# A change to a kernel

A Trainium2 kernel in raw Bass. Each change is traced through the code before it is run; then its result is given, and at the end why.

## The inputs

From the reference program:

~~~python
D_MODEL = 1024
BATCH = 1
SEQ = 1024
DEPTH = 2
CHUNK = 64
N_A_LAYERS = DEPTH // 2
N_B_LAYERS = DEPTH - N_A_LAYERS
SSM_GROUP = 16
N_GROUPS = D_MODEL // SSM_GROUP
SSM_STATE = 64
DT_MIN = 1e-3
DT_MAX = 1e-1
N_HEADS = 8
HEAD_DIM = 64
V_DIM = 2 * HEAD_DIM
ROT_DIM = HEAD_DIM // 4
ROPE_THETA = 500000.0
Q_BLOCK = 128
LAMBDA_INIT_STD = 0.1
FFN_HIDDEN = ((8 * D_MODEL + 3 * 256 - 1) // (3 * 256)) * 256
EPS = 1e-6
kernel_name = "s5_then_shared_kv_diff_attention_trunk"
~~~

The reference program's inputs, by name, type and shape:

~~~text
x: float32 [1, 1024, 1024]
norm_mix_g: float32 [2, 1024]
norm_ffn_g: float32 [2, 1024]
ffn_w1: float32 [2, 1024, 2816]
ffn_w3: float32 [2, 1024, 2816]
ffn_w2: float32 [2, 2816, 1024]
ssm_lam_re: float32 [1, 64, 64]
ssm_lam_im: float32 [1, 64, 64]
ssm_log_dt: float32 [1, 64]
ssm_b_re: float32 [1, 64, 64, 16]
ssm_b_im: float32 [1, 64, 64, 16]
ssm_c_re: float32 [1, 64, 16, 64]
ssm_c_im: float32 [1, 64, 16, 64]
ssm_d: float32 [1, 1024]
ssm_w_glu: float32 [1, 1024, 2048]
kv_norm_g: float32 [1024]
w_kv: float32 [1024, 2048]
attn_w_q: float32 [1, 1024, 1024]
attn_lq1: float32 [1, 64]
attn_lk1: float32 [1, 64]
attn_lq2: float32 [1, 64]
attn_lk2: float32 [1, 64]
attn_subln_g: float32 [1, 128]
attn_w_o: float32 [1, 1024, 1024]
final_norm_g: float32 [1024]
~~~

## The kernel

This version passes the check below. Parts that the changes do not touch are left out, as marked.

~~~python
import math
from contextlib import ExitStack
import concourse.bass as bass
import numpy as np
from concourse import mybir
F32 = mybir.dt.float32
F32R = mybir.dt.float32r
ALU = mybir.AluOpType
ACT = mybir.ActivationFunctionType
AX = mybir.AxisListType
P = 128
L = 1024
D = 1024
KT = D // P
# ... lines 15 to 17 left out
NC = L // T
# ... lines 19 to 24 left out
NH = 8
VD = 128
EPS = 1e-6
# ... lines 28 to 33 left out
def trunk(nc, a, out):
    base = (nc.sbuf_base + 31) // 32 * 32
    def sb(name, shape, kb, dt=F32):
        return nc.alloc_sbuf_tensor_at(name, shape, dt, offset=base + int(kb * 1024))
    ident = sb("ident", [P, P], 0)
# ... lines 39 to 46 stand in the diff
    ms = sb("ms", [P, 8], 3.03125)
    rt = sb("rt", [P, 8], 3.0625)
    rs = sb("rs", [P, 8], 3.09375)
    mx = sb("mx", [P, 16], 3.125)
    nb = sb("nb", [P, 16], 3.1875)
    es = sb("es", [P, 16], 3.25)
    er = sb("er", [P, 16], 3.3125)
    ec = sb("ec", [P, 8], 3.375)
    h = sb("h", [P, KT, L], 4)
    x_hi = sb("x_hi", [P, KT, L], 36, F32R)
    x_lo = sb("x_lo", [P, KT, L], 68, F32R)
    wa = [sb("wa_hi", [P, KT, 256], 100, F32R), sb("wa_lo", [P, KT, 256], 108, F32R)]
    wb = [sb("wb_hi", [P, KT, 256], 116, F32R), sb("wb_lo", [P, KT, 256], 124, F32R)]
    wc = [sb("wc_hi", [P, 2, D], 132, F32R), sb("wc_lo", [P, 2, D], 140, F32R)]
    raw_a = sb("raw_a", [P, KT, 256], 148)
    raw_b = sb("raw_b", [P, KT, 256], 156)
# ... lines 63 to 84 stand in the diff
    cr = sb("cr", [P, HP, T + 1, CH], 52)
    cn = sb("cn", [P, HP, T + 1, CH], 61)
# ... lines 87 to 95 left out
    ident4 = sb("ident4", [32, P], 171.5)
# ... lines 97 to 108 left out
    part = sb("part", [P, 4, NC], 32)
# ... lines 110 to 120 stand in the diff
        consts_in, params_in, h_in = sem("consts_in"), sem("params_in"), sem("h_in")
        bc_in = sem("bc_in")
        u_in = [sem(f"u_in{k}") for k in range(4)]
        sq_done, part_done, ssq_done, rms_pe, rms_ms, rms_rt, rms_rs = map(
            sem, "sq_done part_done ssq_done rms_pe rms_ms rms_rt rms_rs".split())
        u_done, u_pool = sem("u_done"), sem("u_pool")
        dve, act, pool = sem("dve_steps"), sem("act_steps"), sem("pool_steps")
        prm_exp, prm_arg, prm_sin, prm_done = map(sem, "prm_exp prm_arg prm_sin prm_done".split())
        w_hi, w_scaled = sem("w_hi_done"), sem("w_scaled")
        w_tab, c_tab, dd_done = sem("w_tab"), sem("c_tab"), sem("dd_done")
        s5_full, s5_act, s5_dve = sem("s5_full"), sem("s5_act"), sem("s5_dve")
        scan_done, z_hi = sem("scan_done"), sem("z_hi_done")
        a_in, b_in, c_in = sem("a_loaded"), sem("b_loaded"), sem("c_loaded")
        a_rdy, b_rdy, c_rdy = sem("a_split"), sem("b_split"), sem("c_split")
        tile, act_ev, dve_ev = sem("tile_done"), sem("act_evacuated"), sem("dve_evacuated")
        sig_done, h_add = sem("sig_done"), sem("h_added")
# ... lines 137 to 150 stand in the diff
        out_done = [sem("out_done0"), sem("out_done1")]
# ... lines 152 to 160 left out
        def s5_batches(eng, want, body):
            for n, (kind, hf, k) in enumerate(kinds):
                if (kind, hf) in want:
# ... lines 164 to 178 stand in the diff
                sp.dma_start(u[:, 16 * k:16 * k + 16, :], a["x_u"][:, 16 * k:16 * k + 16, :])\
                    .then_inc(u_in[k], 16)
            for t, name in ((b_raw[0], "ssm_b_re"), (b_raw[1], "ssm_b_im"), (c_raw[0], "ssm_c_re"),
                            (c_raw[1], "ssm_c_im"), (g_b, "g_b"), (d_two, "d_two"),
                            (g_two, "g_two")):
                sp.dma_start(t[:], a[name]).then_inc(bc_in, 16)
# ... lines 185 to 200 left out
            def ffn(layer, n0):
# ... lines 202 to 204 left out
                with sp.Fori(1, FP) as i:
                    load(raw_a, chunk(f"w1_{layer}", i), a_in, a_rdy, i + n0)
                    load(raw_b, chunk(f"w3_{layer}", i), b_in, b_rdy, i + n0)
                    load(raw_c, chunk(f"w2_{layer}", i), c_in, c_rdy, i + layer * FP)
# ... lines 209 to 245 stand in the diff
            ffn(1, N_F1)
            for k in range(KT):
                sp.wait_ge(nf, 24 + k + 1)
                sp.dma_start(out[:, k, :], tmp[k % 2][:, :]).then_inc(out_done[k % 2], 16)
            sp.wait_ge(out_done[0], 16 * KT // 2)
            sp.wait_ge(out_done[1], 16 * KT // 2)
        @block.gpsimd
        def _(pl):
            steps = [0]
            def step(ins):
                steps[0] += 1
                ins.then_inc(pool, 1)
                pl.wait_ge(pool, steps[0])
# ... lines 259 to 264 left out
            for hf in range(2):
# ... lines 266 to 281 left out
                for n in range(2):
                    b = b_raw[n][:, half, :].unsqueeze(2).to_broadcast([P, HP, 4, CH])
# ... lines 284 to 307 stand in the diff
            def ffn(layer, n0, t0, free, hi0):
                ab(n0, free, hi0)
                def c_chunk(i, hi):
                    for x in range(2):
                        split(raw_c, wc, x, c_in, i + layer * FP, c_rdy, i * 12 + (t0 + 1), hi + x,
                              rows=True)
                with pl.Fori(0, FP - 1) as i:
                    c_chunk(i, i * 6 + (hi0 + 4))
                    ab(i + (n0 + 1), [i * 12 + (t0 + 1 + k) for k in range(4)], i * 6 + (hi0 + 6))
# ... lines 317 to 347 stand in the diff
        def two(n):
            return ps[:, 2 * n:2 * n + 2, :]
        def wide(t):
            return t.rearrange("p (b c) -> p b c", b=2)
        PT_USES = [(q, k0, min(4, q + 1 - k0)) for q in range(8) for k0 in range(0, q + 1, 4)]
        def pt_of(q):
            return [n for n, use in enumerate(PT_USES) if use[0] == q]
        def h_ready(m, k):
            return ((h_add, KT), (dve_ev, D_KVQ - 8 + k + 1), (dve_ev, D_WO + k + 1),
# ... lines 357 to 363 stand in the diff
                b = n % 8
# ... lines 365 to 427 left out
            def product(slot, w, wcols, x, ks=range(KT), rows=None):
                for k in ks:
                    if rows is not None:
                        pe.wait_ge(nlo, rows + k + 1)
                    for n, (wn, xn) in enumerate(((0, 0), (0, 1), (1, 0))):
                        for c in range(2):
                            ins = pe.matmul(ps[:, 2 * slot + c, :], w[wn][:, k, wcols],
                                            x[xn][:, k, 512 * c:512 * c + 512],
                                            start=(k == ks[0] and n == 0), stop=(k == ks[-1] and n == 2))
                ins.then_inc(tile, 1)
# ... lines 438 to 457 left out
            def spread(o, b, col, done):
                for t in range(KT):
                    ins = pe.matmul(o[:, b + t // 4, P * (t % 4):P * (t % 4) + P],
                                    col[:, t:t + 1].to_broadcast([P, P]), ident[:, :],
                                    start=True, stop=True)
                ins.then_inc(done, 1)
            def ffn(layer, n0, d0, a0, rows):
# ... lines 465 to 470 left out
                def body(i, last):
# ... lines 472 to 483 left out
                    for n in range(8):
# ... lines 485 to 489 left out
                        else:
                            pe.wait_ge(dve_ev, i * 10 + (d0 + (1, 0, 2, 0, 3, 4, 5, 6)[n]))
# ... lines 492 to 495 left out
                body(FP - 1, True)
# ... lines 497 to 538 stand in the diff
                for n in pt_of(q):
# ... lines 540 to 590 stand in the diff
                    pe.wait_ge(ready, 2 * (N_WO + i) + n % 2 + 1)
                    if i:
                        pe.wait_ge(dve_ev, D_WO + n + 1)
# ... lines 594 to 597 left out
            for t in range(KT):
                ins = pe.matmul(ps[:, 7, t:t + 1], tmp[2][:, P * t:P * t + P], ones[:, :],
# ... lines 600 to 604 left out
        def _(ac):
            steps = [0]
            def step(ins):
                steps[0] += 1
                ins.then_inc(act, 1)
                ac.wait_ge(act, steps[0])
# ... lines 611 to 688 left out
                def high(x, n):
                    ac.wait_ge(dve_ev, n)
                    ac.activation(hid[0][:, x, :], tmp[2][:, :], ACT.Copy).then_inc(hid_h, 1)
# ... lines 692 to 700 left out
                body(FP - 1, True)
# ... lines 702 to 727 stand in the diff
            def turned_p(i, q):
                for n in pt_of(q):
                    _, k0, cnt = PT_USES[n]
                    c0 = P * (q % 2)
                    ac.wait_ge(pt_tr, i * 12 + (n + 1))
                    ac.activation(pt_hi[:, k0:k0 + cnt, c0:c0 + P],
                                  ps[:, 4 + n % 2, 0:P * cnt].rearrange("p (k c) -> p k c", c=P),
# ... lines 735 to 768 stand in the diff
        @block.vector
        def _(ve):
            steps = [0]
            def step(ins, wait=True):
                steps[0] += 1
                ins.then_inc(dve, 1)
                if wait:
                    ve.wait_ge(dve, steps[0])
# ... lines 777 to 788 left out
            ts(p(8), p(8), PI_F, -PI_F, ALU.min, ALU.max).then_inc(prm_arg, 1)
            step(tt(p(16), p(0), p(0), ALU.mult), False)
# ... lines 791 to 797 stand in the diff
            ve.wait_ge(prm_exp, 2)
# ... lines 799 to 944 left out
                def low(k):
                    ve.wait_ge(nhi, KT * m + k + 1)
                    tt(x_lo[:, k, :], tmp[k % 2][:, :], x_hi[:, k, :], ALU.subtract).then_inc(nlo, 1)
# ... lines 948 to 973 left out
                body(FP - 1, True)
# ... lines 975 to 1003 stand in the diff
                    flat = ps[:, 2 * s:2 * s + 2, :].rearrange("p b c -> p (b c)")
                    ve.wait_ge(sc, i * 16 + (n + 1))
                    ve.memset(flat[0:64, ext - 64:ext], NEG).then_inc(masked, 1)
                    ve.wait_ge(masked, i * 16 + (n + 1))
# ... lines 1008 to 1023 stand in the diff
                    _, k0, cnt = PT_USES[n]
                    c0 = P * (q % 2)
                    ve.wait_ge(pth, i * 12 + (n + 1))
                    if q % 2 == 0 and k0 == 0:
                        ve.memset(pt_hi[:, q + 1, 0:P].bitcast(F32), 0.0)
                        ve.memset(pt_lo[:, q + 1, 0:P].bitcast(F32), 0.0)
# ... lines 1030 to 1065 stand in the diff
                tt(hk, hk, two(k % 4), ALU.add).then_inc(dve_ev, 1)
            norm(2, 3)
            run_ffn(1, T_F1, D_F1, A_F1)
            norm(3, 4)
def kernel(**inputs):
# ... lines 1071 to 1080 left out
    x = i["x"][0]
    lr, li = states(i["ssm_lam_re"][0]), states(i["ssm_lam_im"][0])
# ... lines 1083 to 1090 stand in the diff
        "ident4": np.tile(np.eye(32, dtype=np.float32), (1, 4)),
        "same_j": np.kron(np.eye(T), np.ones((CH, CH))).astype(np.float32),
        "ones": np.ones((P, 1), np.float32),
# ... lines 1094 to 1100 stand in the diff
        "x_u": x.reshape(NC, T, NG, CH).transpose(1, 3, 2, 0).reshape(P, NG, NC),
# ... lines 1102 to 1127 left out
~~~

## The check

Each version is built for the chip and then run in the instruction-level simulator with its race detector on. The run must end, and the outputs must be finite and agree with the reference within bounds. A version can fail by a data race, a semaphore race, a deadlock, NaN or inf, wrong values, a read of memory that it has not written, or a refusal by the build. The simulator fills memory that was never written with NaN and refuses most reads of bytes that still belong to an earlier tile.

## Change 1, to the kernel above

~~~diff
--- before.py
+++ after.py
@@ -39,8 +39,6 @@
     ones = sb("ones", [P, 1], 0.5)
     gains = sb("gains", [P, 5, KT], 0.53125)
     subg = sb("subg", [P, 1], 0.75)
-    cos_t = sb("cos_t", [P, KT, 8], 1)
-    sin_t = sb("sin_t", [P, KT, 8], 1.25)
     lamv = sb("lamv", [P, 4, 64], 1.5)
     lamp = sb("lamp", [P, 2, 64], 2.5)
     lams = sb("lams", [P, 4], 3)
@@ -63,22 +61,28 @@
     raw_c = sb("raw_c", [P, 2, D], 164)
     hid = [sb("hid_hi", [P, 2, L], 172, F32R), sb("hid_lo", [P, 2, L], 180, F32R)]
     tmp = [sb("tmp0", [P, L], 188), sb("tmp1", [P, L], 192), sb("tmp2", [P, L], 196)]
-    stg = [sb("stg_a", [P, KT, 256], 172), sb("stg_b", [P, KT, 256], 180)]
-    rtmp = [sb(f"rope{n}", [P, KT, 4, 8], 188 + n) for n in range(4)]
-    E = [[sb(f"e{s}{q}", [P, L], 100 + 8 * s + 4 * q) for q in range(2)] for s in range(2)]
-    kst = sb("kst", [P, 2, L], 116, F32R)
-    q_hi = sb("q_hi", [P, 2, L], 124, F32R)
-    q_lo = sb("q_lo", [P, 2, L], 132, F32R)
-    v_hi = sb("v_hi", [P, KT, VD], 140, F32R)
-    v_lo = sb("v_lo", [P, KT, VD], 144, F32R)
-    kraw = sb("kraw", [P, KT, 2, 2, 64], 188)
-    qraw = sb("qraw", [P, KT, 2, 2, 64], 148)
-    vraw = sb("vraw", [P, KT, VD], 156)
-    pt_hi = sb("pt_hi", [P, KT, 256], 160, F32R)
-    pt_lo = sb("pt_lo", [P, KT, 256], 168, F32R)
-    otf = sb("otf", [P, L], 176)
-    osq = sb("osq", [P, L], 180)
-    onf = sb("onf", [P, L], 184)
+    cos_t = sb("cos_t", [P, L], 132)
+    sin_t = sb("sin_t", [P, L], 136)
+    xk = [sb("xk0", [P, L], 140), sb("xk1", [P, L], 144)]
+    stg = [sb("stg_a", [P, KT, 256], 164), sb("stg_b", [P, KT, 256], 196)]
+    rk_hi = [sb("rk_hi0", [P, L], 172, F32R), sb("rk_hi1", [P, L], 176, F32R)]
+    rk_lo = [sb("rk_lo0", [P, L], 180, F32R), sb("rk_lo1", [P, L], 184, F32R)]
+    rk = [sb("rk0", [P, L], 188), sb("rk1", [P, L], 192)]
+    kst = [sb(f"kst{n}", [P, 2, L], kb, F32R) for n, kb in enumerate((148, 100))]
+    q_hi = [sb(f"q_hi{n}", [P, 2, L], kb, F32R) for n, kb in enumerate((156, 108))]
+    q_lo = [sb(f"q_lo{n}", [P, 2, L], kb, F32R) for n, kb in enumerate((164, 116))]
+    v_hi = sb("v_hi", [P, KT, VD], 124, F32R)
+    v_lo = sb("v_lo", [P, KT, VD], 128, F32R)
+    e1 = [sb("e1_q0", [P, P], 1), sb("e1_q1", [P, 2 * P], 1.5)] \
+        + [sb(f"e1_{n}", [P, L], kb) for n, kb in enumerate((132, 136, 140))] * 2
+    e2 = [sb(f"e2_{n}", [P, L], kb) for n, kb in enumerate((144, 196))]
+    dg = [sb(f"dg{n}", [P, P], 204 + 0.5 * n) for n in range(4)]
+    pt_hi = sb("pt_hi", [P, KT, 256], 172, F32R)
+    pt_lo = sb("pt_lo", [P, KT, 256], 180, F32R)
+    otf = sb("otf", [P, L], 188)
+    osq = sb("osq", [P, L], 192)
+    onf = osq
+    vraw = sb("vraw", [P, KT, VD], 200)
     u = sb("u", [P, NG, NC], 172)
     wr = sb("wr", [P, HP, T, CH], 36)
     wi = sb("wi", [P, HP, T, CH], 44)
@@ -110,11 +114,13 @@
     ssq = sb("ssq", [P, NC], 34)
     rfull = sb("rfull", [P, NC], 34.5)
     same_j = sb("same_j", [P, P], 35)
+    perm = sb("perm", [P, P], 3.5)
     sq = [sb("sq0", [P, 16, NC], 36), sb("sq1", [P, 16, NC], 44)]
     prm = sb("prm", [P, 24, NP], 92)
     g_b = sb("g_b", [P, NP, CH], 96)
     pt4 = [sb(f"pt4_{n}", [P, 4, NP], 102 + n) for n in range(4)]
-    scr = nc.dram_tensor("kvq_scratch", [L, 4 * D], F32).ap()
+    scr_kq = [nc.dram_tensor(name, [2, 2, NH * 64, L], F32).ap() for name in ("k_scratch", "q_scratch")]
+    scr_v = nc.dram_tensor("v_scratch", [L, D], F32).ap()
     with ExitStack() as ctx:
         ps = ctx.enter_context(nc.psum_tensor("ps", [P, 8, 512], F32))
         sem = lambda name: ctx.enter_context(nc.semaphore(name))
@@ -137,14 +143,14 @@
         hid_h, hid_l = sem("hid_hi_done"), sem("hid_lo_done")
         nsq, nacc, ncol, nms, nrt, nrs, nbc, nf, nhi, nlo = map(
             sem, "n_sq n_acc n_col n_ms n_rt n_rs n_bcast n_full n_hi n_lo".split())
-        roped, stored = sem("roped"), [sem("stored_a"), sem("stored_b")]
+        rot_in, rotp, rsum, rhi, rlo = map(sem, "rot_in rot_permuted rot_sum rot_hi rot_lo".split())
+        stored, v_stored = [sem("stored_0"), sem("stored_1")], [sem("v_stored_a"), sem("v_stored_b")]
         lam_d, lam_e, lam_done = sem("lam_d"), sem("lam_e"), sem("lam_done")
-        kq_in, v_in = sem("kq_loaded"), sem("v_loaded")
-        kq_tr, kq_hi, kq_lo = sem("kq_transposed"), sem("kq_hi_done"), sem("kq_lo_done")
+        kq_in, v_in = [sem("kq_loaded_0"), sem("kq_loaded_1")], sem("v_loaded")
         vh_done, vl_done = sem("v_hi_done"), sem("v_lo_done")
         sc, masked, mxd, nbd, exd = map(sem, "scores masked max_done negmax exp_done".split())
-        er_done, ec_done, e2_done, p_done = map(sem, "er_done ec_done e2_done p_done".split())
-        pt_tr, pth, ptz, ptl = map(sem, "pt_transposed pt_hi_done pt_zeroed pt_lo_done".split())
+        er_done, ec_done, p_done = map(sem, "er_done ec_done p_done".split())
+        pt_tr, pth, ptl = map(sem, "pt_transposed pt_hi_done pt_lo_done".split())
         pv, oc, oq = sem("pv_done"), sem("o_copied"), sem("o_squared")
         ocol, oms, ort, ors, obc, onfd, onh, onl = map(
             sem, "o_col o_ms o_rt o_rs o_bcast o_full o_hi o_lo".split())
@@ -164,15 +170,15 @@
                     body(n, kind, hf, k)
         N_GLU, N_F0, N_KVQ, N_WO, N_F1 = 0, 4, 4 + FP, 10 + FP, 12 + FP
         FT = 12 * FP
-        T_GLU, T_F0, T_KVQ, T_WO, T_F1 = 0, 16, 16 + FT, 28 + FT, 36 + FT
+        T_GLU, T_F0, T_KVQ, T_WO, T_F1 = 0, 16, 16 + FT, 40 + FT, 48 + FT
         FA, FD = 2 * FP, 10 * FP
-        A_GLU, A_F0, A_KVQ, A_WO, A_F1 = 4, 12, 12 + FA, 24 + FA, 24 + FA
-        D_GLU, D_F0, D_KVQ, D_WO, D_F1 = 4, 12, 12 + FD, 12 + FD, 20 + FD
+        A_GLU, A_F0, A_KVQ, A_WO, A_F1 = 4, 12, 12 + FA, 32 + FA, 32 + FA
+        D_GLU, D_F0, D_KVQ, D_WO, D_F1 = 4, 12, 12 + FD, 28 + FD, 36 + FD
         block = ctx.enter_context(nc.Block())
         @block.sync
         def _(sp):
             for t, name in ((ident, "ident"), (same_j, "same_j"), (ones, "ones"), (gains, "gains"),
-                            (ident4, "ident4"), (subg, "subg"), (cos_t, "cos_t"), (sin_t, "sin_t"), (lamv, "lamv")):
+                            (ident4, "ident4"), (subg, "subg"), (perm, "perm"), (lamv, "lamv")):
                 sp.dma_start(t[:], a[name]).then_inc(consts_in, 16)
             sp.dma_start(prm[:, 0:3, :], a["ssm_prm"]).then_inc(params_in, 16)
             for k in range(4):
@@ -209,37 +215,52 @@
             ffn(0, N_F0)
             load(raw_a, chunk("w_kvq", 0), a_in, a_rdy, N_KVQ)
             load(raw_b, chunk("w_kvq", 1), b_in, b_rdy, N_KVQ)
-            def store(c):
-                if c // 4 == 1:
-                    sp.wait_ge(act_ev, A_KVQ + c + 1)
-                else:
-                    sp.wait_ge(roped, c + 1 if c < 4 else c - 3)
-                sp.dma_start(scr[:, 256 * c:256 * c + 256].rearrange("(k p) c -> p k c", p=P),
-                             stg[c % 2][:, :, :]).then_inc(stored[c % 2], 16)
+            sp.wait_ge(tile, T_KVQ)
+            sp.dma_start(cos_t[:, :], a["cos_t"]).then_inc(rot_in, 16)
+            sp.dma_start(sin_t[:, :], a["sin_t"]).then_inc(rot_in, 16)
+            def store_kq(g, n):
+                sp.wait_ge(rlo, 8 * g + n + 1)
+                for part_, t in enumerate((rk_hi, rk_lo)):
+                    sp.dma_start(scr_kq[g][part_, n // 4, P * (n % 4):P * (n % 4) + P, :],
+                                 t[n % 2][:, :].bitcast(F32)).then_inc(stored[n % 2], 16)
+            def store_v(c):
+                sp.wait_ge(act_ev, A_KVQ + 8 + c + 1)
+                sp.dma_start(scr_v[:, 256 * c:256 * c + 256].rearrange("(k p) c -> p k c", p=P),
+                             stg[c % 2][:, :, :]).then_inc(v_stored[c % 2], 16)
             for i in range(6):
                 if i < 5:
                     load(raw_a, chunk("w_kvq", 2 * i + 2), a_in, a_rdy, N_KVQ + i + 1)
                     load(raw_b, chunk("w_kvq", 2 * i + 3), b_in, b_rdy, N_KVQ + i + 1)
-                store(2 * i)
-                store(2 * i + 1)
-            sp.wait_ge(stored[0], 96)
-            sp.wait_ge(stored[1], 96)
-            def kqv(i, first=False):
-                if not first:
-                    sp.wait_ge(kq_tr, i * 8)
-                for t, c0 in ((kraw, 0), (qraw, 2 * D)):
-                    for s, twice in ((0, 0), (0, 1), (1, 0), (1, 1)):
-                        sp.dma_start(t[:, :, s, twice, :],
-                                     scr[:, bass.ds(i * 64 + (c0 + 512 * s), 64)]
-                                     .rearrange("(k p) c -> p k c", p=P)).then_inc(kq_in, 16)
-                if not first:
-                    sp.wait_ge(vl_done, i)
-                sp.dma_start(vraw[:, :, :], scr[:, bass.ds(i * 128 + D, 128)]
+                if i // 2 == 1:
+                    store_v(2 * (i - 2))
+                    store_v(2 * (i - 2) + 1)
+                else:
+                    for n in range(4):
+                        store_kq(i // 4, 4 * (i % 2) + n)
+            for n in range(2):
+                sp.wait_ge(stored[n], 256)
+                sp.wait_ge(v_stored[n], 32)
+            def load_kq(i, n):
+                for g, part_, r0, t in ((0, 0, 0, kst), (0, 1, 64, kst), (1, 0, 0, q_hi), (1, 0, 64, q_hi),
+                                        (1, 1, 0, q_lo), (1, 1, 64, q_lo)):
+                    sp.dma_start(t[n][r0:r0 + 64, :, :].bitcast(F32),
+                                 scr_kq[g][part_, :, bass.ds(i * 64, 64), :].rearrange("s d t -> d s t"))\
+                        .then_inc(kq_in[n], 16)
+            def load_v(i):
+                sp.dma_start(vraw[:, :, :], scr_v[:, bass.ds(i * 128, 128)]
                              .rearrange("(k p) c -> p k c", p=P)).then_inc(v_in, 16)
-            kqv(0, True)
-            with sp.Fori(1, NH) as i:
-                kqv(i)
-            sp.wait_ge(onl, NH)
+            load_kq(0, 0)
+            load_v(0)
+            load_kq(1, 1)
+            with sp.Fori(0, 3) as j:
+                for n in range(2):
+                    sp.wait_ge(vl_done, j * 2 + (n + 1))
+                    load_v(j * 2 + (n + 1))
+                    sp.wait_ge(sc, j * 32 + (16 * n + 16))
+                    load_kq(j * 2 + (n + 2), n)
+            sp.wait_ge(vl_done, NH - 1)
+            load_v(NH - 1)
+            sp.wait_ge(sc, 16 * (NH - 1))
             for i in range(2):
                 load(raw_a, chunk("w_o", 2 * i), a_in, a_rdy, N_WO + i)
                 load(raw_b, chunk("w_o", 2 * i + 1), b_in, b_rdy, N_WO + i)
@@ -284,24 +305,19 @@
                     pl.tensor_scalar(bz4[n][:, :, :, 0, :], b, 1.0, None, ALU.mult)
                     ins = pl.memset(bz4[n][:, :, :, 1, :], 0.0)
                 ins.then_inc(c_tab, 1)
-            def split(raw, w, x, loaded, n, ready, used, hi, rows=False, gain=None, sc=None):
+            def split(raw, w, x, loaded, n, ready, used, hi, rows=False):
                 pl.wait_ge(loaded, n * 16 + 16)
                 if used is not None:
                     pl.wait_ge(tile, used)
                 view = (lambda t: t[:, x:x + 1, :]) if rows else (lambda t: t[:, :, 128 * x:128 * x + 128])
-                if gain is not None:
-                    g = gains[:, gain, :].unsqueeze(2).to_broadcast([P, KT, 128])
-                    pl.tensor_tensor(view(raw), view(raw), g, ALU.mult).then_inc(w_scaled, 1)
-                    pl.wait_ge(w_scaled, sc)
                 one = ones[:, 0:1].unsqueeze(2).to_broadcast(view(raw).shape)
                 pl.tensor_tensor(view(w[0]), view(raw), one, ALU.mult).then_inc(w_hi, 1)
                 pl.wait_ge(w_hi, hi)
                 pl.tensor_tensor(view(w[1]), view(raw), view(w[0]), ALU.subtract).then_inc(ready, 1)
-            def ab(n, free, hi, gain=None, sc=None):
+            def ab(n, free, hi):
                 for k, (raw, w, loaded, ready) in enumerate(
                         ((raw_a, wa, a_in, a_rdy), (raw_b, wb, b_in, b_rdy)) * 2):
-                    split(raw, w, k // 2, loaded, n, ready, free[k] if free else None, hi + k,
-                          gain=gain, sc=None if gain is None else sc + k)
+                    split(raw, w, k // 2, loaded, n, ready, free[k] if free else None, hi + k)
             ab(N_GLU, None, 1)
             with pl.Fori(1, 4) as i:
                 ab(i + N_GLU, [i * 4 + (T_GLU - 3 + k) for k in range(4)], i * 4 + 1)
@@ -317,31 +333,47 @@
                 c_chunk(FP - 1, (FP - 1) * 6 + hi0 + 4)
             ffn(0, N_F0, T_F0, [T_GLU + 13 + k for k in range(4)], 17)
             hi1 = 17 + 6 * FP
-            ab(N_KVQ, [T_KVQ - 19, T_KVQ - 10, T_KVQ - 9, T_KVQ - 8], hi1, gain=1, sc=1)
+            def kvq_split(n, free, hi, gain, sc):
+                for k, (raw, w, loaded, ready) in enumerate(((raw_a, wa, a_in, a_rdy),
+                                                             (raw_b, wb, b_in, b_rdy))):
+                    pl.wait_ge(loaded, n * 16 + 16)
+                    for x in range(2):
+                        v = raw[:, :, 128 * x:128 * x + 128]
+                        pl.tensor_tensor(v, v, gains[:, gain, :].unsqueeze(2).to_broadcast([P, KT, 128]),
+                                         ALU.mult).then_inc(w_scaled, 1)
+                    pl.wait_ge(w_scaled, sc + 2 * k + 1)
+                    pl.wait_ge(tile, free[k])
+                    for x in range(2):
+                        v, w_h, w_l = (t[:, :, 128 * x:128 * x + 128] for t in (raw, *w))
+                        pl.tensor_tensor(w_h, v, ones[:, 0:1].unsqueeze(2).to_broadcast([P, KT, 128]),
+                                         ALU.mult).then_inc(w_hi, 1)
+                        pl.wait_ge(w_hi, hi + 2 * k + x)
+                        pl.tensor_tensor(w_l, v, w_h, ALU.subtract).then_inc(ready, 1)
+            kvq_split(N_KVQ, [T_KVQ - 10, T_KVQ - 8], hi1, 1, 1)
             for i0, i1, gain in ((1, 4, 1), (4, 6, 2)):
                 with pl.Fori(i0, i1) as i:
-                    ab(i + N_KVQ, [i * 2 + (T_KVQ - 1), i * 2 + T_KVQ] * 2, i * 4 + hi1,
-                       gain=gain, sc=i * 4 + 1)
-            def head(i):
+                    kvq_split(i + N_KVQ, [i * 4 + (T_KVQ - 2), i * 4 + T_KVQ], i * 4 + hi1,
+                              gain, i * 4 + 1)
+            def split_v(i):
                 pl.wait_ge(v_in, i * 16 + 16)
-                if not isinstance(i, int):
-                    pl.wait_ge(pv, i * 4)
                 pl.tensor_tensor(v_hi[:, :, :], vraw[:, :, :],
                                  ones[:, 0:1].unsqueeze(2).to_broadcast([P, KT, VD]), ALU.mult)\
                     .then_inc(vh_done, 1)
                 pl.wait_ge(vh_done, i + 1)
                 pl.tensor_tensor(v_lo[:, :, :], vraw[:, :, :], v_hi[:, :, :], ALU.subtract)\
                     .then_inc(vl_done, 1)
-                for q in range(8):
-                    pl.wait_ge(ec_done, i * 8 + q + 1)
-                    e2 = E[1][q % 2][:, 0:(q + 1) * P]
-                    pl.tensor_tensor(e2, e2, ec[:, q:q + 1].to_broadcast([P, (q + 1) * P]), ALU.mult)\
-                        .then_inc(e2_done, 1)
-            head(0)
+            def low_x(i):
+                pl.wait_ge(onh, i + 1)
+                x1, x2 = (x[:, bass.ds(i, 1), :].rearrange("p o c -> p (o c)") for x in (x_lo, x_hi))
+                pl.tensor_tensor(x1, onf[:, :], x2, ALU.subtract).then_inc(onl, 1)
+            split_v(0)
             with pl.Fori(1, NH) as i:
-                head(i)
+                pl.wait_ge(pv, i * 4)
+                split_v(i)
+                low_x(i - 1)
+            low_x(NH - 1)
             hi2 = hi1 + 24
-            pl.wait_ge(onl, NH)
+            pl.wait_ge(pv, 4 * NH)
             ab(N_WO, None, hi2)
             ab(N_WO + 1, [T_WO + 1, T_WO + 3, T_WO + 2, T_WO + 4], hi2 + 4)
             ffn(1, N_F1, T_F1, [T_WO + 5, T_WO + 7, T_WO + 6, T_WO + 8], hi2 + 8)
@@ -357,7 +389,7 @@
                     (dve_ev, D_F1 + FD - 8 + k + 1))[m]
         @block.tensor
         def _(pe):
-            pe.wait_ge(consts_in, 16 * 9)
+            pe.wait_ge(consts_in, 16 * 8)
             pe.wait_ge(ssq_done, 1)
             pe.matmul(ps[:, 7, 0:NC], same_j[:, :], ssq[:, :], start=True, stop=True).then_inc(rms_pe, 1)
             def batch(n, kind, hf, k):
@@ -497,42 +529,51 @@
             columns(0)
             ffn(0, N_F0, D_F0, A_F0, 0)
             columns(1)
-            with pe.Fori(0, 6) as i:
-                for s, (w, ready) in enumerate(((wa, a_rdy), (wb, b_rdy))):
-                    pe.wait_ge(ready, i * 2 + (2 * N_KVQ + 2))
-                    pe.wait_ge(act_ev, i * 2 + (A_KVQ - 1 + s))
-                    for t in range(KT):
-                        for k in range(KT):
-                            if t == 0 and s == 0:
-                                pe.wait_ge(nlo, KT + k + 1)
-                            for n, (wn, xn) in enumerate(((0, 0), (0, 1), (1, 0))):
-                                ins = pe.matmul(ps[:, 4 * s + t // 2, 256 * (t % 2):256 * (t % 2) + 256],
-                                                xs[xn][:, k, P * t:P * t + P], w[wn][:, k, :],
-                                                start=(k == 0 and n == 0), stop=(k == 7 and n == 2))
-                    ins.then_inc(tile, 1)
-            def turn(i):
-                pe.wait_ge(kq_in, i * 128 + 128)
-                for v in range(8):
-                    src, s, t0 = (kraw, qraw)[v // 4], v // 2 % 2, 4 * (v % 2)
-                    if v >= 2:
-                        pe.wait_ge(kq_lo, i * 8 + (v - 1))
-                    for t in range(4):
-                        ins = pe.transpose(ps[:, 4 + v % 2, P * t:P * t + P],
-                                           src[:, t0 + t, s, :, :].rearrange("p a b -> p (a b)"),
-                                           ident[:, :])
-                    ins.then_inc(kq_tr, 1)
-            def scores(i, q):
+            def rotated(g, a0):
+                def permuted(i, y):
+                    pe.wait_ge(act_ev, i * 4 + (a0 + y + 1))
+                    pe.wait_ge(dve_ev, i * 4 + (D_KVQ + 8 * g + y - 1))
+                    for c in range(2):
+                        ins = pe.matmul(ps[:, 4 + 2 * (y % 2) + c, :], perm[:, :],
+                                        xk[y % 2][:, 512 * c:512 * c + 512], start=True, stop=True)
+                    ins.then_inc(rotp, 1)
+                with pe.Fori(0, 2) as i:
+                    for y in range(4):
+                        w, ready = ((wa, a_rdy), (wb, b_rdy))[y // 2]
+                        pe.wait_ge(ready, i * 2 + (2 * N_KVQ + 8 * g + y % 2 + 1))
+                        pe.wait_ge(act_ev, i * 4 + (a0 + y - 1))
+                        product(y % 2, w, halves[y % 2], xs, rows=KT if g == 0 and y == 0 else None)
+                        if y:
+                            permuted(i, y - 1)
+                    permuted(i, 3)
+            rotated(0, A_KVQ)
+            for c in range(4):
+                s, (w, ready) = c % 2, ((wa, a_rdy), (wb, b_rdy))[c % 2]
+                pe.wait_ge(ready, 2 * N_KVQ + 4 + 2 * (c // 2) + 2)
+                pe.wait_ge(dve_ev, D_KVQ + 8)
+                pe.wait_ge(act_ev, A_KVQ + 8 + max(0, c - 1))
+                for t in range(KT):
+                    for k in range(KT):
+                        for n, (wn, xn) in enumerate(((0, 0), (0, 1), (1, 0))):
+                            ins = pe.matmul(ps[:, 4 * s + t // 2, 256 * (t % 2):256 * (t % 2) + 256],
+                                            xs[xn][:, k, P * t:P * t + P], w[wn][:, k, :],
+                                            start=(k == 0 and n == 0), stop=(k == 7 and n == 2))
+                ins.then_inc(tile, 2)
+            rotated(1, A_KVQ + 12)
+            def scores(i, q, n):
                 for s in range(2):
-                    if q == 0 and s == 0:
-                        pe.wait_ge(kq_lo, i * 8 + 8)
                     if q:
                         pe.wait_ge(exd, i * 16 + (2 * q - 1 + s))
+                    elif isinstance(i, int) and i == 0:
+                        pe.wait_ge(dve_ev, D_WO)
+                    else:
+                        pe.wait_ge(exd, i * 16 + (s - 1))
                     ext = (q + 1) * P
                     for c in range(0, ext, 512):
-                        n = max(256, min(512, ext - c))
+                        w = max(256, min(512, ext - c))
                         for part_, qq in enumerate((q_hi, q_lo)):
-                            ins = pe.matmul(ps[:, 2 * s + c // 512, 0:n], qq[:, s, P * q:P * q + P],
-                                            kst[:, s, c:c + n], start=(part_ == 0), stop=(part_ == 1))
+                            ins = pe.matmul(ps[:, 2 * s + c // 512, 0:w], qq[n][:, s, P * q:P * q + P],
+                                            kst[n][:, s, c:c + w], start=(part_ == 0), stop=(part_ == 1))
                     ins.then_inc(sc, 1)
             def turn_p(i, q):
                 pe.wait_ge(p_done, i * 8 + (q + 1))
@@ -540,51 +581,54 @@
                     _, k0, cnt = PT_USES[n]
                     if n >= 2:
                         pe.wait_ge(ptl, i * 12 + (n - 1))
+                    elif not (isinstance(i, int) and i == 0):
+                        pe.wait_ge(ptl, i * 12 + (n - 1))
                     for k in range(cnt):
-                        ins = pe.transpose(ps[:, 4 + n % 2, P * k:P * k + P],
-                                           E[0][q % 2][:, P * (k0 + k):P * (k0 + k) + P], ident[:, :])
+                        ins = pe.matmul(ps[:, 4 + n % 2, P * k:P * k + P],
+                                        e1[q][:, P * (k0 + k):P * (k0 + k) + P], dg[q % 4][:, :],
+                                        start=True, stop=True)
                     ins.then_inc(pt_tr, 1)
             def values(i, b):
                 if b == 0:
                     pe.wait_ge(vl_done, i + 1)
                 if b >= 2:
                     pe.wait_ge(oq, i * 4 + (b - 1))
+                elif not (isinstance(i, int) and i == 0):
+                    pe.wait_ge(onfd, i)
                 pe.wait_ge(ptl, i * 12 + (pt_of(2 * b + 1)[-1] + 1))
                 for k in range(2 * b + 2):
                     for n, (vv, pp) in enumerate(((v_hi, pt_hi), (v_hi, pt_lo), (v_lo, pt_hi))):
                         ins = pe.matmul(ps[:, 6 + b % 2, 0:256], vv[:, k, :], pp[:, k, :],
                                         start=(k == 0 and n == 0), stop=(k == 2 * b + 1 and n == 2))
                 ins.then_inc(pv, 1)
-            def head(i, last):
-                scores(i, 0)
-                scores(i, 1)
-                turn_p(i, 0)
-                for q in range(2, 8):
-                    if q % 2 == 0 and q > 2:
-                        pass
-                    if q % 2 == 0:
-                        scores(i, q)
-                        turn_p(i, q - 1)
-                    else:
-                        scores(i, q)
-                        values(i, q // 2 - 1)
-                        turn_p(i, q - 1)
-                turn_p(i, 7)
-                values(i, 3)
-                if not last:
-                    turn(i + 1)
-                pe.wait_ge(oq, i * 4 + 4)
-                for t in range(KT):
-                    ins = pe.matmul(ps[:, 7, t:t + 1], osq[:, P * t:P * t + P], ones[:, :],
-                                    start=True, stop=True)
-                ins.then_inc(ocol, 1)
-                pe.wait_ge(ors, i + 1)
-                spread(ps, 6, rs, obc)
+            def step(i, q, n, cur, prev):
+                if cur:
+                    scores(i, q, n)
+                if q % 2 == 0 and (cur if q >= 4 else prev):
+                    values(i, q // 2 - 2) if q >= 4 else values(i - 1, q // 2 + 2)
+                if q == 3 and prev:
+                    pe.wait_ge(ors, i)
+                    spread(ps, 6, rs, obc)
+                if cur if q >= 2 else prev:
+                    turn_p(i, q - 2) if q >= 2 else turn_p(i - 1, q + 6)
+                if q == 2 and prev:
+                    pe.wait_ge(oq, i * 4)
+                    for t in range(KT):
+                        ins = pe.matmul(ps[:, 7, t:t + 1], osq[:, P * t:P * t + P], ones[:, :],
+                                        start=True, stop=True)
+                    ins.then_inc(ocol, 1)
+            def head(i, n, cur=True, prev=True, start=None):
+                if cur:
+                    pe.wait_ge(kq_in[n], start)
+                for q in range(8 if cur else 4):
+                    step(i, q, n, cur, prev)
             pe.wait_ge(act_ev, A_WO)
-            turn(0)
-            with pe.Fori(0, NH - 1) as i:
-                head(i, False)
-            head(NH - 1, True)
+            head(0, 0, prev=False, start=96)
+            with pe.Fori(0, 3) as j:
+                head(j * 2 + 1, 1, start=j * 96 + 96)
+                head(j * 2 + 2, 0, start=j * 96 + 192)
+            head(NH - 1, 1, start=4 * 96)
+            head(NH, 0, cur=False)
             pe.wait_ge(onl, NH)
             for i in range(2):
                 for n, (w, ready) in enumerate(((wa, a_rdy), (wa, a_rdy), (wb, b_rdy), (wb, b_rdy))):
@@ -702,26 +746,32 @@
             norm(0)
             ffn(0, T_F0, D_F0)
             norm(1)
-            def projected(i):
-                for s in range(2):
-                    ac.wait_ge(tile, i * 2 + (T_KVQ + 1 + s))
-                    if not isinstance(i, int):
-                        ac.wait_ge(stored[s], i * 16)
-                    ac.activation(stg[s][:, :, :].rearrange("p (b x) c -> p b (x c)", x=2),
-                                  ps[:, 4 * s:4 * s + 4, :], ACT.Copy).then_inc(act_ev, 1)
-            projected(0)
-            with ac.Fori(1, 6) as i:
-                projected(i)
-            def turned(i):
-                for v in range(8):
-                    dst, s, c0 = (kst, q_hi)[v // 4], v // 2 % 2, 512 * (v % 2)
-                    ac.wait_ge(kq_tr, i * 8 + (v + 1))
-                    ac.activation(dst[:, s, c0:c0 + 512], ps[:, 4 + v % 2, :], ACT.Copy).then_inc(kq_hi, 1)
+            def rotated(g, a0, t0):
+                def high(n):
+                    m = 8 * g + n
+                    ac.wait_ge(rsum, m + 1)
+                    if m >= 2:
+                        ac.wait_ge(stored[n % 2], 32 * (m // 2))
+                    ac.activation(rk_hi[n % 2][:, :], rk[n % 2][:, :], ACT.Copy).then_inc(rhi, 1)
+                for n in range(8):
+                    ac.wait_ge(tile, t0 + n + 1)
+                    ac.activation(wide(xk[n % 2][:, :]), two(n % 2), ACT.Copy).then_inc(act_ev, 1)
+                    if n:
+                        high(n - 1)
+                high(7)
+            rotated(0, A_KVQ, T_KVQ)
+            for c in range(4):
+                ac.wait_ge(tile, T_KVQ + 8 + 2 * c + 2)
+                if c >= 2:
+                    ac.wait_ge(v_stored[c % 2], 16)
+                ac.activation(stg[c % 2][:, :, :].rearrange("p (b x) c -> p b (x c)", x=2),
+                              ps[:, 4 * (c % 2):4 * (c % 2) + 4, :], ACT.Copy).then_inc(act_ev, 1)
+            rotated(1, A_KVQ + 12, T_KVQ + 16)
             def exps(i, q):
-                for s in range(2):
+                for s, e in enumerate((e1[q], e2[q % 2])):
                     ac.wait_ge(nbd, i * 16 + (2 * q + s + 1))
                     ext = (q + 1) * P
-                    ac.activation(E[s][q % 2][:, 0:ext],
+                    ac.activation(e[:, 0:ext],
                                   ps[:, 2 * s:2 * s + 2, :].rearrange("p b c -> p (b c)")[:, 0:ext],
                                   ACT.Exp, bias=nb[:, 2 * q + s:2 * q + s + 1], scale=SCALE,
                                   accum_out=es[:, 2 * q + s:2 * q + s + 1]).then_inc(exd, 1)
@@ -735,34 +785,34 @@
                                   ACT.Copy).then_inc(pth, 1)
             def outputs(i, b):
                 ac.wait_ge(pv, i * 4 + (b + 1))
+                if b == 0 and not (isinstance(i, int) and i == 0):
+                    ac.wait_ge(onl, i)
                 o = ps[:, 6 + b % 2, 0:256]
                 ac.activation(otf[:, 256 * b:256 * b + 256], o, ACT.Copy).then_inc(oc, 1)
                 ac.activation(osq[:, 256 * b:256 * b + 256], o, ACT.Square).then_inc(oq, 1)
-            def head(i, last):
-                exps(i, 0)
-                exps(i, 1)
-                for q in range(2, 8):
+            def step(i, q, cur, prev):
+                if q == 3 and prev:
+                    ac.wait_ge(oms, i)
+                    ac.activation(rt[:, :], ms[:, :], ACT.Sqrt).then_inc(ort, 1)
+                if cur:
                     exps(i, q)
-                    turned_p(i, q - 2)
-                    if q % 2 == 0 and q >= 4:
-                        outputs(i, q // 2 - 2)
-                turned_p(i, 6)
-                outputs(i, 2)
-                turned_p(i, 7)
-                outputs(i, 3)
-                if not last:
-                    turned(i + 1)
-                ac.wait_ge(oms, i + 1)
-                ac.activation(rt[:, :], ms[:, :], ACT.Sqrt).then_inc(ort, 1)
-                ac.wait_ge(onfd, i + 1)
-                ac.wait_ge(onfd, 1)
-                ac.activation(x_hi[:, i, :] if isinstance(i, int) else
-                              x_hi[:, bass.ds(i, 1), :].rearrange("p o c -> p (o c)"),
-                              onf[:, :], ACT.Copy).then_inc(onh, 1)
-            turned(0)
-            with ac.Fori(0, NH - 1) as i:
-                head(i, False)
-            head(NH - 1, True)
+                if q % 2 == 0 and (cur if q >= 4 else prev):
+                    outputs(i, q // 2 - 2) if q >= 4 else outputs(i - 1, q // 2 + 2)
+                if cur if q >= 2 else prev:
+                    turned_p(i, q - 2) if q >= 2 else turned_p(i - 1, q + 6)
+                if q == 3 and prev:
+                    ac.wait_ge(onfd, i)
+                    ac.wait_ge(onfd, 1)
+                    ac.activation(x_hi[:, i - 1, :] if isinstance(i, int) else
+                                  x_hi[:, bass.ds(i - 1, 1), :].rearrange("p o c -> p (o c)"),
+                                  onf[:, :], ACT.Copy).then_inc(onh, 1)
+            def head(i, cur=True, prev=True):
+                for q in range(8 if cur else 4):
+                    step(i, q, cur, prev)
+            head(0, prev=False)
+            with ac.Fori(1, NH) as i:
+                head(i)
+            head(NH, cur=False)
             norm(2)
             ffn(1, T_F1, D_F1)
             norm(3)
@@ -791,7 +841,7 @@
             step(tt(p(17), p(1), p(1), ALU.mult))
             step(tt(p(16), p(16), p(17), ALU.add))
             step(ve.reciprocal(p(20), p(16)))
-            ve.wait_ge(consts_in, 16 * 9)
+            ve.wait_ge(consts_in, 16 * 8)
             step(tt(lamp[:, :, :], lamv[:, 0:4:2, :], lamv[:, 1:4:2, :], ALU.mult))
             ve.tensor_reduce(lams[:, 0:2], lamp[:, :, :], AX.X, ALU.add).then_inc(lam_d, 1)
             ve.wait_ge(prm_sin, 2)
@@ -975,29 +1025,30 @@
             norm(0, 0)
             run_ffn(0, T_F0, D_F0, A_F0)
             norm(1, None)
-            for n, c in enumerate((0, 1, 2, 3, 8, 9, 10, 11)):
-                ve.wait_ge(act_ev, A_KVQ + c + 1)
-                v = stg[c % 2][:, :, :].rearrange("p k (h d) -> p k h d", d=64)
-                x1, x2 = v[:, :, :, 0:8], v[:, :, :, 8:16]
-                cs, sn = (x[:, :, :].unsqueeze(2).to_broadcast([P, KT, 4, 8]) for x in (cos_t, sin_t))
-                t = [x[:, :, :, :] for x in rtmp]
-                step(tt(t[0], x1, cs, ALU.mult), False)
-                step(tt(t[1], x2, sn, ALU.mult), False)
-                step(tt(t[2], x2, cs, ALU.mult), False)
-                step(tt(t[3], x1, sn, ALU.mult))
-                step(tt(x1, t[0], t[1], ALU.subtract))
-                tt(x2, t[2], t[3], ALU.add).then_inc(roped, 1)
-                ve.wait_ge(roped, n + 1)
-            def turned(i):
-                for v in range(8):
-                    s, c0 = v // 2 % 2, 512 * (v % 2)
-                    ve.wait_ge(kq_hi, i * 8 + (v + 1))
-                    if v < 4:
-                        lo = kst[64:P, s, c0:c0 + 512]
-                        tt(lo, ps[64:P, 4 + v % 2, :], lo, ALU.subtract).then_inc(kq_lo, 1)
-                    else:
-                        tt(q_lo[:, s, c0:c0 + 512], ps[:, 4 + v % 2, :], q_hi[:, s, c0:c0 + 512],
-                           ALU.subtract).then_inc(kq_lo, 1)
+            ve.wait_ge(rot_in, 32)
+            def rotated(g, a0):
+                def low(n):
+                    m = 8 * g + n
+                    ve.wait_ge(rhi, m + 1)
+                    if m >= 2:
+                        ve.wait_ge(stored[n % 2], 32 * (m // 2))
+                    tt(rk_lo[n % 2][:, :], rk[n % 2][:, :], rk_hi[n % 2][:, :], ALU.subtract)\
+                        .then_inc(rlo, 1)
+                for n in range(8):
+                    m, x, y = 8 * g + n, xk[n % 2], rk[n % 2]
+                    ve.wait_ge(act_ev, a0 + n + 1)
+                    if m >= 2:
+                        ve.wait_ge(rlo, m - 1)
+                    step(tt(y[:, :], x[:, :], cos_t[:, :], ALU.mult), False)
+                    ve.wait_ge(rotp, m + 1)
+                    tt(wide(x[:, :]), two(2 + n % 2), wide(sin_t[:, :]), ALU.mult).then_inc(dve_ev, 1)
+                    ve.wait_ge(dve_ev, D_KVQ + m + 1)
+                    tt(y[:, :], y[:, :], x[:, :], ALU.add).then_inc(rsum, 1)
+                    if n:
+                        low(n - 1)
+                low(7)
+            rotated(0, A_KVQ)
+            rotated(1, A_KVQ + 12)
             def maxima(i, q):
                 for s in range(2):
                     n, ext = 2 * q + s, (q + 1) * P
@@ -1008,16 +1059,17 @@
                     ve.tensor_reduce(mx[:, n:n + 1], flat[:, 0:ext], AX.X, ALU.max).then_inc(mxd, 1)
                     ve.wait_ge(mxd, i * 16 + (n + 1))
                     ts(nb[:, n:n + 1], mx[:, n:n + 1], -SCALE, None, ALU.mult).then_inc(nbd, 1)
-            def sums(i, q):
+            def combined(i, q):
                 ve.wait_ge(exd, i * 16 + (2 * q + 2))
                 ve.reciprocal(er[:, 2 * q:2 * q + 2], es[:, 2 * q:2 * q + 2]).then_inc(er_done, 1)
                 ve.wait_ge(er_done, i * 8 + (q + 1))
-                ts(ec[:, q:q + 1], er[:, 2 * q + 1:2 * q + 2], lams[:, 3:4], None, ALU.mult)\
-                    .then_inc(ec_done, 1)
-            def combined(i, q):
-                ve.wait_ge(e2_done, i * 8 + (q + 1))
-                e1, e2 = (E[s][q % 2][:, 0:(q + 1) * P] for s in range(2))
-                ve.scalar_tensor_tensor(out=e1, in0=e1, scalar=er[:, 2 * q:2 * q + 1], in1=e2,
+                ve.scalar_tensor_tensor(out=ec[:, q:q + 1], in0=es[:, 2 * q:2 * q + 1],
+                                        scalar=er[:, 2 * q + 1:2 * q + 2], in1=lams[:, 3:4],
+                                        op0=ALU.mult, op1=ALU.mult).then_inc(ec_done, 1)
+                ts(dg[q % 4][:, :], ident[:, :], er[:, 2 * q:2 * q + 1], None, ALU.mult)
+                ve.wait_ge(ec_done, i * 8 + (q + 1))
+                p1_, p2_ = (e[:, 0:(q + 1) * P] for e in (e1[q], e2[q % 2]))
+                ve.scalar_tensor_tensor(out=p1_, in0=p2_, scalar=ec[:, q:q + 1], in1=p1_,
                                         op0=ALU.mult, op1=ALU.add).then_inc(p_done, 1)
             def turned_p(i, q):
                 for n in pt_of(q):
@@ -1030,36 +1082,31 @@
                     tt(pt_lo[:, k0:k0 + cnt, c0:c0 + P],
                        ps[:, 4 + n % 2, 0:P * cnt].rearrange("p (k c) -> p k c", c=P),
                        pt_hi[:, k0:k0 + cnt, c0:c0 + P], ALU.subtract).then_inc(ptl, 1)
-            def head(i, last):
-                maxima(i, 0)
-                for q in range(1, 8):
-                    sums(i, q - 1)
+            def step_(i, q, cur, prev):
+                if q == 3 and prev:
+                    ve.wait_ge(ocol, i)
+                    ts(ms[:, :], ps[:, 7, 0:KT], 1.0 / VD, EPS, ALU.mult, ALU.add).then_inc(oms, 1)
+                if cur if q else prev:
+                    combined(i, q - 1) if q else combined(i - 1, 7)
+                if q == 3 and prev:
+                    ve.wait_ge(ort, i)
+                    ve.reciprocal(rs[:, :], rt[:, :]).then_inc(ors, 1)
+                if cur:
                     maxima(i, q)
-                    combined(i, q - 1)
-                    if q >= 2:
-                        turned_p(i, q - 2)
-                sums(i, 7)
-                combined(i, 7)
-                turned_p(i, 6)
-                turned_p(i, 7)
-                if not last:
-                    turned(i + 1)
-                ve.wait_ge(ocol, i + 1)
-                ts(ms[:, :], ps[:, 7, 0:KT], 1.0 / VD, EPS, ALU.mult, ALU.add).then_inc(oms, 1)
-                ve.wait_ge(ort, i + 1)
-                ve.reciprocal(rs[:, :], rt[:, :]).then_inc(ors, 1)
-                ve.wait_ge(obc, i + 1)
-                ve.scalar_tensor_tensor(out=wide(onf[:, :]), in0=wide(otf[:, :]), scalar=subg[:, 0:1],
-                                        in1=two(3), op0=ALU.mult, op1=ALU.mult).then_inc(onfd, 1)
-                ve.wait_ge(onh, i + 1)
-                x1, x2 = ((x[:, i, :] if isinstance(i, int) else
-                           x[:, bass.ds(i, 1), :].rearrange("p o c -> p (o c)")) for x in (x_lo, x_hi))
-                tt(x1, onf[:, :], x2, ALU.subtract).then_inc(onl, 1)
+                if q == 3 and prev:
+                    ve.wait_ge(obc, i)
+                    ve.scalar_tensor_tensor(out=wide(onf[:, :]), in0=wide(otf[:, :]), scalar=subg[:, 0:1],
+                                            in1=two(3), op0=ALU.mult, op1=ALU.mult).then_inc(onfd, 1)
+                if cur if q >= 2 else prev:
+                    turned_p(i, q - 2) if q >= 2 else turned_p(i - 1, q + 6)
+            def head(i, cur=True, prev=True):
+                for q in range(8 if cur else 4):
+                    step_(i, q, cur, prev)
             ve.wait_ge(lam_done, 1)
-            turned(0)
-            with ve.Fori(0, NH - 1) as i:
-                head(i, False)
-            head(NH - 1, True)
+            head(0, prev=False)
+            with ve.Fori(1, NH) as i:
+                head(i)
+            head(NH, cur=False)
             for k in range(KT):
                 ve.wait_ge(tile, T_WO + k + 1)
                 hk = wide(h[:, k, :])
@@ -1083,8 +1130,14 @@
     dt = states(np.broadcast_to(i["ssm_log_dt"][0][:, None], (NG, 64)))
     pos = np.arange(L, dtype=np.float32)
     freq = np.float32(500000.0) ** (-np.arange(8, dtype=np.float32) * np.float32(2.0) / np.float32(16))
-    ang = (pos[:, None] * freq[None, :]).astype(np.float32)
-    by_tile = lambda v: v.reshape(KT, P, 8).transpose(1, 0, 2)
+    ang = (freq[:, None] * pos[None, :]).astype(np.float32)
+    rest = np.zeros((48, L), np.float32)
+    cos_t = np.concatenate([np.cos(ang), np.cos(ang), rest + 1] * 2)
+    sin_t = np.concatenate([np.sin(ang), np.sin(ang), rest] * 2)
+    perm = np.zeros((P, P), np.float32)
+    for d in range(8):
+        for r0 in (0, 64):
+            perm[r0 + d + 8, r0 + d], perm[r0 + d, r0 + d + 8] = -1, 1
     g_mix = i["norm_mix_g"][0].reshape(NP, 2, 1, CH)
     data = {
         "ident": np.eye(P, dtype=np.float32),
@@ -1094,7 +1147,7 @@
         "gains": np.stack([tiles(i["norm_ffn_g"][0]), tiles(i["kv_norm_g"]), tiles(i["norm_mix_g"][1]),
                            tiles(i["norm_ffn_g"][1]), tiles(i["final_norm_g"])], 1),
         "subg": i["attn_subln_g"][0][:, None],
-        "cos_t": by_tile(np.cos(ang)), "sin_t": by_tile(np.sin(ang)),
+        "cos_t": cos_t, "sin_t": sin_t, "perm": perm,
         "lamv": np.broadcast_to(np.stack([i[f"attn_{n}"][0] for n in ("lq1", "lk1", "lq2", "lk2")])[None],
                                 (P, 4, 64)),
         "ssm_prm": np.stack([lr, li, dt], 1),
~~~

### Trace

1. The diff, in order.
 - SBUF map: `cos_t`, `sin_t`, `xk` at 132-148; `stg` at 164 and 196; `rk_hi`, `rk_lo`, `rk` at 172-196; two sets of `kst`/`q_hi`/`q_lo` at 148-172 and 100-124; `v_hi`/`v_lo` at 124-132; `e1`, `e2`, `dg`, `perm`; `onf = osq`.
 - DRAM scratch is split into k, q and v.
 - Semaphores: `rot_in`, `rotp`, `rsum`, `rhi`, `rlo`, `v_stored`, two `kq_in`; several removed. Constants `T_`, `A_`, `D_` change.
 - SP: rotary table loads, `store_kq`, `store_v`, `load_kq`, `load_v`.
 - Pool: `split` loses its gain; `kvq_split`, `split_v`, `low_x` are new.
 - PE: `rotated`, V products, a software-pipelined head, transposition through `dg`.
 - ACT and DVE: matching steps.
 - Host: transposed tables and `perm`.

2. Small areas. `perm` takes 3.5-4.0 KiB, and `ec` ends at 3.375 KiB plus 32 bytes; `h` starts at 4. `e1_q1` covers 1.5-2.5, which is `lamv`; DVE reads `lamv` in the prologue, and exps come after the whole projection. The highest byte of the added buffers is `dg3`'s, at 206 KiB above base, against 224 KiB active. The constants list now has 8 entries, and both printed waits say `16 * 8`. These close.

3. Tile counts. K adds 8, V adds 4 times 2, Q adds 8: 24, so `T_WO = 40 + FT` from `T_KVQ = 16 + FT`. ACT adds 8 + 4 + 8 = 20, and DVE 16. All match. `then_inc(tile, 2)` on a matmul is unusual: the Trainium skill's overview says compute semaphores increment by 1. No printed line shows a builder refusal, so this stays a small doubt.

4. Pool's `kvq_split`: when may it overwrite `wa` and `wb`? In the loop the waits are `i * 4 + (T_KVQ - 2)` and `i * 4 + T_KVQ`. For i=1, `wa` was read by K products y=0,1, tiles T_KVQ+1 and +2; the wait is +2. `wb` waits for +4. For i=3, the last reader of `wa` is V chunk c=0, tile value +10, and the wait is 12-2=10. For i=5, Q y=1 gives 18, and the wait is 18. The loop closes.

5. The first call is `kvq_split(N_KVQ, [T_KVQ - 10, T_KVQ - 8], hi1, 1, 1)`. Here the previous reader is the last chunk of FFN 0. Which tile is the last to read `wa` columns 128:256? The removed call gave four waits, `[T_KVQ - 19, T_KVQ - 10, T_KVQ - 9, T_KVQ - 8]`, and `ab` walks `((raw_a, ...), (raw_b, ...)) * 2` with half `k // 2`. So they guard, in turn, `wa` half 0, `wb` half 0, `wa` half 1, `wb` half 1.

6. Check against the PE order. The body of `ffn` that issues these products is left out, so the order is taken from the printed guards. `ffn` makes 12 tiles per chunk, 4 of products and 8 of c. In the Pool loop the guards are `i * 12 + (t0 + 1 + k)`; for the last chunk, i=FP-1, with t0+12*FP = T_KVQ, they give -11, -10, -9, -8. The value -19 for k=0 fits a product moved 8 tiles ahead, before the c tiles at -18 to -11. That leaves -10, -9, -8 for `wb` half 0, `wa` half 1, `wb` half 1. Could `wa` half 1 be -10 instead? Then `wb` half 0 would be -9 or later, and the passing version's guard of -10 for it would be short. So the second half of `wa` is read by the matmuls that finish at T_KVQ-9.

7. The new Pool stream for k=0: `pl.wait_ge(loaded, ...)`; two gain multiplies on `raw_a`; `pl.wait_ge(w_scaled, 2)` (sc+0+1 = 2); `pl.wait_ge(tile, T_KVQ - 10)`. Then x=0 writes `wa` columns 0:128 and waits `w_hi`; x=1 writes `w_h` = `wa_hi[:, :, 128:256]`, then `w_l`. Does anything between the wait and x=1 carry tile T_KVQ-9? `w_hi` is raised only by Pool. `a_in` comes from a load that followed the earlier `a_rdy`. The preceding `c_chunk(FP - 1, ...)` waits tile `(FP-1)*12 + T_F0 + 1` = T_KVQ-11. The wait for -8 comes only at k=1, after both writes. So PE reads of `wa[:, :, 128:256]` for tile -9 and Pool's write to the same bytes are unordered. Semaphores are the only cross-engine order, by the Trainium skill's architecture page.

8. `wb` waits -8, later than both of its readers at -10 and -8, so it closes.

9. Attention buffers. `load_kq(j*2+n+2, n)` waits `sc` at 16, 32, ..., 96, each the full 16 scores of the head that used the set. `kq_in[0]` counts 96, 192, 288, 384 for heads 0, 2, 4, 6; `kq_in[1]` the same for 1, 3, 5, 7. The PE starts agree: `j * 96 + 96`, `j * 96 + 192`, `4 * 96`.

10. `e1[2]` and `e1[5]` share 132. Before `exps(i, 5)` ACT has run `turned_p(i, 2)` in step 4, which waits for `pt_tr`. `e1[7]` of the prior head is turned in step 1 and rewritten at step 4. `e2[q % 2]` is reread by `combined(q-2)`, before `maxima(q)` in DVE order. `dg[q % 4]` is rewritten in step q+1, after `turned_p(q-2)`. Its write has no increment, but `p_done` on a later instruction of the strict FIFO queue follows it.

11. `onf = osq`: the PE column sums at q=2 read it; DVE overwrites at q=3 after `obc`; ACT and Pool read; `outputs(i, 0)` at q=4 waits `onl >= i`. `values(i, 0)` waits `onfd >= i` before writing bank 6. Pool `low_x(i-1)` follows `pv >= 4*i`, reached at PE q=2, so no cycle appears.

12. Arithmetic: `ec = es1 * er2 * lams[3]`, then P1 + ec*P2, times er1 through `dg`, is the old combination. `perm` gives -x2 and +x1 for the rotation. The values are right if ordering holds.

13. The fault met first is in step 7: the tile guard is one product short for half of `wa`. It needs no particular timing, since a race detector judges missing order. The doubt about the increment of 2 ranks below it, as does the left-out FFN body. The forecast is a data race between Pool and PE on `wa` at the start of the KVQ projection.

Verdict before the run: it fails with a data race (chance of passing: 13 in 100).

### Result

The version failed with a data race.

~~~text
RaceCondition: Single-core race (core 0)
WRITE(wa_hi_67) without proper synchronization with prior op READ(wa_hi_67) which is PE instruction #4533, but this WRITE is only synchronized with PE instructions through #4529.
Prior Instruction I-2573 :  PE Matmult out=[dt.float32@ps_set+2560:[[4096, 128], [1, 512]]] in=[dt.float32r@x_lo_66_set+512:[[8192, 128], [1, 512]], dt.float32r@wa_hi_67_set+128:[[2048, 128], [1, 128]]] start_tensor_calc=False stop_tensor_calc=False tile_size=(128, 128) tile_position=(0, 0) 
Current Instruction I-683 :  PL TensorTensor out=[dt.float32r@wa_hi_67_set+128:[[2048, 128], [256, 8], [1, 128]]] in=[dt.float32@raw_a_73_set+128:[[2048, 128], [256, 8], [1, 128]], dt.float32@ones_50_set:[[1, 128], [0, 8], [0, 128]]] op=AluOpType.mult  update:S[w_hi_done]++1
~~~

## Trying a fix

Step 7 found it. Pool I-683 is the `w_hi` write of `wa_hi` columns 128:256 (`wa_hi_67_set+128`); PE I-2573, #4533, reads them for tile T_KVQ-9. The wait for `T_KVQ - 10` likely covers PE only through #4529. The `wb` guard and loop guards hold.

~~~diff
--- before.py
+++ after.py
@@ -350,5 +350,5 @@
                         pl.wait_ge(w_hi, hi + 2 * k + x)
                         pl.tensor_tensor(w_l, v, w_h, ALU.subtract).then_inc(ready, 1)
-            kvq_split(N_KVQ, [T_KVQ - 10, T_KVQ - 8], hi1, 1, 1)
+            kvq_split(N_KVQ, [T_KVQ - 9, T_KVQ - 8], hi1, 1, 1)
             for i0, i1, gain in ((1, 4, 1), (4, 6, 2)):
                 with pl.Fori(i0, i1) as i:
~~~

The wait for `T_KVQ - 9` puts both halves of `wa` behind their last FFN reader. The old kernel waited for the same count before this half, and PE needs nothing from this call to reach it, so no cycle is added. No counter or space total changes. The remaining risk is a second fault in the rebuilt projection or attention that this early race hid; the printed counts and buffer reuses there appear to close. Chance of passing: 79 in 100.

The patched version failed with a data race.

~~~text
RaceCondition: Single-core race (core 0)
WRITE(xk0_83) without proper synchronization with prior op READ(xk0_83) which is DVE instruction #613, but this WRITE is only synchronized with DVE instructions through #612.
Prior Instruction I-7939 : DVE TensorTensor wait:S[act_evacuated]>=35 out=[dt.float32@rk0_91_set:[[1024, 128], [1, 1024]]] in=[dt.float32@xk0_83_set:[[1024, 128], [1, 1024]], dt.float32@cos_t_81_set:[[1024, 128], [1, 1024]]] op=AluOpType.mult  update:S[dve_steps]++1
Current Instruction I-7941 : DVE TensorTensor wait:S[rot_permuted]>=1 out=[dt.float32@xk0_83_set:[[1024, 128], [1, 1024]]] in=[dt.float32@ps_set+2048:[[4096, 128], [1, 1024]], dt.float32@sin_t_82_set:[[1024, 128], [1, 1024]]] op=AluOpType.mult  update:S[dve_evacuated]++1
~~~

### A second try, on top of the first

The first fault is gone: the message names neither Pool nor `wa_hi`, and a second race now shows. I-7939, DVE #613, multiplies `xk0` by `cos_t` into `rk0` and raises only `dve_steps`. The change wrote it as `step(..., False)`, so DVE never waits for it. I-7941 waits for `rotp`, but PE only waited for ACT's copy, which says nothing of #613, and then writes `xk0`. Its knowledge of DVE ends at #612. Queue order is not completion, so the overwrite may meet a read still in flight. A repair must make DVE wait for the cosine product before that write. Letting `step` wait does so with the increment already made; it serves all 16 blocks of both `rotated` calls, and precedes the sum's read of `y`.

~~~diff
--- before.py
+++ after.py
@@ -1040,5 +1040,5 @@
                     if m >= 2:
                         ve.wait_ge(rlo, m - 1)
-                    step(tt(y[:, :], x[:, :], cos_t[:, :], ALU.mult), False)
+                    step(tt(y[:, :], x[:, :], cos_t[:, :], ALU.mult))
                     ve.wait_ge(rotp, m + 1)
                     tt(wide(x[:, :]), two(2 + n % 2), wide(sin_t[:, :]), ALU.mult).then_inc(dve_ev, 1)
~~~

The wait makes the read of `xk` complete before the sine product overwrites it. `step` already counts this instruction, and the blocks are unrolled in Python, so the `dve` count stays exact and no cycle can form. The other same-engine reuses appear ordered by waits: `rk` by DVE's own wait for `rlo`, and `dg`, `er`, `ec` and `pt_lo` by waits that return through PE or ACT. The remaining risk is a further fault in attention, which neither run is shown to have reached. Chance of passing: 80 in 100.

The patched version passed the check.

The run confirms both hunks together; the patched version was not run on a chip. The first hunk had removed the first report; the second was not tested without it. They cure by ordering each overwrite, the second giving up DVE's run past the unfinished cosine product. Try 2's "PE only waited for ACT's copy" and "never waits for it" are false: `permuted` also waits on `dve_ev`, and DVE waits on `dve_ev` after the overwrite. Try 1's "the printed counts and buffer reuses there appear to close" did not hold for the reuse of `xk`.

## Why change 1 failed

`ab` waited before each half, so the second half of `wa` had its own guard, T_KVQ - 9. `kvq_split` waits once per buffer, and that wait has to cover the latest reader of everything written before the next wait on `tile`. The rule is from the Trainium skill's architecture page: engines synchronize only through semaphores, and unsynced access to the same memory is a real hazard. A chip could therefore use new weights in the FFN product that ends at tile T_KVQ - 9; no run on one is shown.

The second fault lies within one engine. The check wants an overwrite of `x` ordered behind the completion of the earlier read, even when both instructions sit in DVE's queue. The removed rotary code had that order: `step(tt(t[3], x1, sn, ALU.mult))` waited before `x1` was written. In the new code the wait for `dve_ev` follows the overwrite and comes too late. The runs show what the check demands; they do not show that a chip gives wrong values there.

The trace in hindsight. The forecast was right. Step 7 decided it. Step 6 rested on the left-out FFN body and inferred tile T_KVQ - 9 from the old guards; the message confirms a PE reader of the second half after the guarded point, and the next run no longer reports it. Step 8 calls the wait for T_KVQ - 8 later than both readers of `wb`; it equals the second reader's tile, which is enough, so its conclusion stands. The failed run had already got past the build with `then_inc(tile, 2)`, the doubt in step 3, and the patched version keeps that line and passes, so this check accepts it. The trace never followed the DVE lines of `rotated`, where the unwaited cosine product precedes a write to the same `x`. The first race hid that one, and step 12's "The values are right if ordering holds" left it open.

To carry over. When several per-half waits before an overwrite are merged into one per buffer, check that the remaining wait covers the latest reader of every half written before the next such wait, especially at the first call, where the previous phase issued its readers in another order. Then check that before each new overwrite within one engine some wait, direct or through another engine, or an explicit drain covers the earlier read.
